# A change to a kernel

A Trainium2 kernel in Tile for eight cores. Each change is traced through the code before it is run; then its result is given, and at the end why.

## The inputs

From the reference program:

~~~python
D_MODEL = 1024
BATCH = 1
SEQ = 1024
DEPTH = 2
GRID_W = 64
N_EVEN = (DEPTH + 1) // 2
N_ODD = DEPTH // 2
EPS = 1e-6
DA_HEADS = 4
DA_HEAD_DIM = 64
DA_WIDTH = DA_HEADS * 2 * DA_HEAD_DIM
Q_BLOCK = 128
T5_BUCKETS = 32
T5_MAX_DIST = 128
LRU_WIDTH = D_MODEL // 2
LRU_BLOCKS = 8
LRU_BLOCK = LRU_WIDTH // LRU_BLOCKS
CONV_W = 4
CONV_PAD = (2, 1)
LRU_C = 8.0
EVEN_IN = 4 * DA_WIDTH + 2 * LRU_WIDTH
EVEN_MIX = DA_WIDTH + LRU_WIDTH
NA_HEADS = 16
NA_HEAD_DIM = 64
NA_WIDTH = NA_HEADS * NA_HEAD_DIM
NA_WIN_R = 8
NA_WIN_C = 16
ODD_IN = 4 * NA_WIDTH
kernel_name = "hybrid_diffattn_rglru_natten_encoder"
_drawn_inputs = setup_float32
def setup_float32(seed: int = 0) -> dict:
    key = jax.random.key(0)
    ks = jax.random.split(key, 24)
    f32 = jnp.float32
    D = D_MODEL
    nrm = lambda k, shape, s: jax.random.normal(k, shape, f32) * s
    a0 = jax.random.uniform(ks[16], (N_EVEN, 2, LRU_WIDTH), f32, 0.9, 0.999)
    p0 = a0 ** (1.0 / LRU_C)
    lru_lambda = jnp.log(p0) - jnp.log1p(-p0)
    return {
        "x": nrm(ks[0], (BATCH, SEQ, D), 1.0),
        "c": nrm(ks[1], (BATCH, D), 1.0),
        "ada_w": nrm(ks[2], (DEPTH, D, 3 * D), 0.5 * D ** -0.5),
        "ada_b": nrm(ks[3], (DEPTH, 3 * D), 0.01),
        "norm_g": 1.0 + nrm(ks[4], (DEPTH, D), 0.02),
        "final_g": 1.0 + nrm(ks[5], (D,), 0.02),
        "t5_table": nrm(ks[6], (DA_HEADS, T5_BUCKETS), 0.5),
        "even_w_in": nrm(ks[7], (N_EVEN, D, EVEN_IN), D ** -0.5),
        "even_w_out": nrm(ks[8], (N_EVEN, EVEN_MIX, D), EVEN_MIX ** -0.5),
        "da_lam": nrm(ks[9], (N_EVEN, 4, DA_HEAD_DIM), 0.1),
        "da_subln_g": 1.0 + nrm(ks[10], (N_EVEN, 2 * DA_HEAD_DIM), 0.02),
        "lru_conv_w": nrm(ks[11], (N_EVEN, CONV_W, LRU_WIDTH), CONV_W ** -0.5),
        "lru_conv_b": nrm(ks[12], (N_EVEN, LRU_WIDTH), 0.01),
        "lru_w_a": nrm(ks[13], (N_EVEN, 2, LRU_BLOCKS, LRU_BLOCK, LRU_BLOCK), LRU_BLOCK ** -0.5),
        "lru_b_a": nrm(ks[14], (N_EVEN, 2, LRU_WIDTH), 0.01),
        "lru_w_x": nrm(ks[15], (N_EVEN, 2, LRU_BLOCKS, LRU_BLOCK, LRU_BLOCK), LRU_BLOCK ** -0.5),
        "lru_b_x": nrm(ks[17], (N_EVEN, 2, LRU_WIDTH), 0.01),
        "lru_lambda": lru_lambda,
        "odd_w_in": nrm(ks[18], (N_ODD, D, ODD_IN), D ** -0.5),
        "odd_w_out": nrm(ks[19], (N_ODD, NA_WIDTH, D), NA_WIDTH ** -0.5),
        "na_rpb": nrm(ks[20], (N_ODD, NA_HEADS, 2 * NA_WIN_R - 1, 2 * NA_WIN_C - 1), 0.3),
    }
def setup_float32(seed=0):
    import zlib
    import numpy as np
    out = dict(_drawn_inputs(seed))
    spreads = {}
    factors = {'norm_g': 5.652,
     't5_table': 6.088,
     'da_lam': 8.0,
     'da_subln_g': 8.0,
     'lru_conv_b': 4.292,
     'lru_b_a': 8.0,
     'lru_b_x': 8.0,
     'na_rpb': 7.455}
    for name, (base, spread) in spreads.items():
        noise = np.random.default_rng([zlib.crc32(name.encode()), seed]).standard_normal(out[name].shape)
        drawn = base * np.exp(spread * noise) if base else spread * noise
        out[name] = __import__('jax').numpy.asarray(drawn.astype(out[name].dtype))
    for name, factor in factors.items():
        out[name] = (out[name] * factor).astype(out[name].dtype)
    return out
def setup_inputs():
    return {k: jnp.asarray(v).astype(jnp.bfloat16) for k, v in setup_float32(0).items()}
~~~

## The kernel

This version passes the check below. Parts that the changes do not touch are left out, as marked.

~~~python
import numpy as np
import ml_dtypes
import concourse.bass as bass
from concourse import mybir
BF = mybir.dt.bfloat16
HF = mybir.dt.float16
F32 = mybir.dt.float32
A = mybir.AluOpType
AF = mybir.ActivationFunctionType
X = mybir.AxisListType.X
ALL = ("core_a", "core_b", "hbm")
GROUPS = [list(range(8))]
EPS = 1e-6
NEG = -1.0e30
def input_shard_spec():
    return {
        "x": (None, ALL, None),
        "ada_w": (None, None, ALL),
        "ada_b": (None, ALL),
        "lru_conv_w": (None, None, ALL),
        "lru_conv_b": (None, ALL),
        "lru_w_a": (None, None, ALL, None, None),
# ... lines 23 to 27 left out
def _bucket(rel):
    nb, max_exact = 16, 8
    n = np.abs(rel)
    nf = np.maximum(n, 1).astype(np.float32)
    large = max_exact + (
        np.log(nf / np.float32(max_exact)) / np.float32(np.log(128 / max_exact)) * np.float32(nb - max_exact)
    ).astype(np.int32)
    large = np.minimum(large, nb - 1)
    return np.where(rel > 0, nb, 0) + np.where(n < max_exact, n, large)
def _constants():
# ... lines 38 to 44 left out
    for rh in range(2):
# ... lines 46 to 55 left out
    ident = np.eye(128, dtype=np.float32)
    packed = np.concatenate([ident, ident[::-1]], axis=1)
    return onehot.astype(bf), packed.astype(np.float16), np.concatenate(masks, axis=1).astype(bf)
def kernel(tc, ins, outs):
    _body(tc, ins, outs, None)
def _body(tc, ins, outs, dbg):
    nc = tc.nc
    with (
        tc.sbuf_pool(name="sb", bufs=1) as sb,
        tc.sbuf_pool(name="wk", bufs=2) as wk,
        tc.psum_pool(name="ps", bufs=2) as ps,
        tc.tile_pool(name="dr", bufs=1, space=bass.MemoryType.DRAM) as dr,
    ):
        E = mybir.EngineType
        with tc.manual_schedule(engines={E.PE, E.Activation}):
            _emit(tc, nc, ins, outs, sb, wk, ps, dr, dbg or (lambda *a: None))
def _emit(tc, nc, ins, outs, sb, wk, ps, dr, dbg):
# ... lines 73 to 76 left out
    SYNC = mybir.DependencyInfo(mybir.DependencyClass.Sync, mybir.DependencyReason.DATA)
    def pp(shape, dt=F32, name="pp"):
        return ps.tile(shape, dt, name=name, tag="pp", bufs=2)
    def ps2(shape, dt=F32, name="S"):
        return ps.tile(shape, dt, name=name, tag="S", bufs=2)
    def ps1(shape, dt=F32, name="PT"):
        return ps.tile(shape, dt, name=name, tag="PT", bufs=2)
    def load(out, in_, gate=None, eng=None):
        d = (eng or nc.sync).dma_start(out=out, in_=in_)
        if gate is not None:
            tc.add_manual_dep(d.ins, gate.ins.name, SYNC)
        return d
    def warm(n):
        w = ps1([128, 512], name="warm")
        for _ in range(n):
            nc.tensor.matmul(w[:], lhsT=onesb[:], rhs=xrow[:, 0:512], start=True, stop=True)
    nc.scalar.preload_act_table_set("exp_and_others")
    xrow = sb.tile([128, 1024], BF, name="xrow")
    load(xrow[:], ins["x"][0])
    vra = sb.tile([30, 128], BF, name="vra")
    vrb = sb.tile([10, 128], BF, name="vrb")
    nc.vector.memset(vrb[:], 0.0)
    wab = sb.tile([128, 2, 128], BF, name="wab")
    nc.vector.memset(wab[:], 0.0)
    load(vra[0:8, :], ins["c"][0].rearrange("(r f) -> r f", f=128), eng=nc.scalar)
    pk = sb.tile([128, 256], HF, name="pk")
    load(pk[:], pk_d[:, :])
    ident = pk[:, 0:128]
    flip = pk[:, 128:256]
    ada0 = sb.tile([128, 8, 384], BF, name="ada0", tag="ada0")
# ... lines 107 to 111 left out
    dalam = sb.tile([128, 4, 64], BF, name="dalam")
# ... lines 113 to 121 left out
    W0 = sb.tile([128, 8, 640], BF, name="W0", tag="W0")
    win0 = ins["even_w_in"][0].rearrange("(k p) (j c) -> p k j c", p=128, c=512)
    def load_w0(j, gate=None):
        load(W0[:, :, j * 128:(j + 1) * 128], win0[:, :, j, bass.ds(h_sp * 128, 128)], gate)
    t5c = sb.tile([32, 1], BF, name="t5c")
    onehot = sb.tile([32, 2048], BF, name="onehot", tag="oh")
# ... lines 128 to 132 left out
    mhalf = sb.tile([128, 8], F32, name="mhalf")
    nc.vector.memset(mhalf[:], -0.5)
    ones = sb.tile([128, 128], HF, name="ones")
    nc.vector.memset(ones[:], 1.0)
    onesb = sb.tile([128, 128], BF, name="onesb")
    nc.vector.memset(onesb[:], 1.0)
    cst = sb.tile([128, 3], F32, name="cst")
    nc.vector.memset(cst[:, 0:1], 1.0)
    nc.vector.memset(cst[:, 1:2], float(np.log(0.25)))
    nc.vector.memset(cst[:, 2:3], EPS)
    xpad = sb.tile([64, 1027], HF, name="xpad")
    nc.vector.memset(xpad[:, 0:2], 0.0)
    nc.vector.memset(xpad[:, 1026:1027], 0.0)
    RP = 768
    rz = sb.tile([2, RP], BF, name="rz")
    nc.vector.memset(rz[:], 0.0)
    def rstd_col(ssq, n, cols, name):
        ms = wk.tile([128, cols], F32, name=name + "_ms", tag="rs_ms")
        nc.vector.tensor_scalar(ms[:], ssq, 1.0 / n, EPS, A.mult, A.add)
        r = wk.tile([128, cols], F32, name=name, tag="rs_r")
        nc.gpsimd.tensor_tensor(r[:], ms[:], mhalf[:, 0:cols], A.pow)
        return r
    junk = sb.tile([128, 1024], BF, name="junk")
    identb = sb.tile([128, 128], BF, name="identb")
    nc.vector.tensor_copy(identb[:], ident)
    ssq0 = wk.tile([128, 2], F32, name="ssq0")
    nc.scalar.activation(junk[:, 0:512], xrow[:, 0:512], AF.Square, accum_out=ssq0[:, 0:1])
    load(vrb[9:10, :], ins["lru_lambda"][0].rearrange("d c -> (d c)").unsqueeze(0), eng=nc.scalar)
    load(vrb[0:1, :], ins["da_subln_g"][0:1, :], eng=nc.scalar)
    load(dalam[:].rearrange("p a b -> p (a b)"),
         ins["da_lam"][:, :, :].rearrange("o a b -> o (a b)").to_broadcast([128, 256]), eng=nc.scalar)
    junk2 = sb.tile([128, 512], BF, name="junk2")
    nc.vector.tensor_tensor_reduce(junk2[:], xrow[:, 512:1024], xrow[:, 512:1024], 1.0, 0.0, A.mult, A.add,
                                   accum_out=ssq0[:, 1:2])
    sst = wk.tile([128, 1], F32, name="sst")
    nc.vector.tensor_tensor(sst[:], ssq0[:, 0:1], ssq0[:, 1:2], A.add)
    r0 = rstd_col(sst[:], 1024, 1, "rstd0")
    pv = pp([128, 30], BF, name="pv")
    nc.tensor.transpose(pv[:], vra[:], identb[0:30, 0:30])
    vc = sb.tile([128, 30], F32, name="vc")
    nc.vector.tensor_copy(vc[:], pv[:])
    th = wk.tile([128, 8], F32, name="th")
    nc.scalar.activation(th[:], vc[:, 0:8], AF.Tanh, scale=0.5)
    xh = sb.tile([128, 1024], HF, name="xh", tag="xh")
    for q in range(2):
        nc.vector.tensor_scalar(xh[:, q * 512:(q + 1) * 512], xrow[:, q * 512:(q + 1) * 512], r0[:], None, A.mult)
    cact = sb.tile([128, 8, 2], BF, name="cact")
    def c_act():
        nc.vector.scalar_tensor_tensor(th[:], th[:], 1.0, vc[:, 0:8], A.add, A.mult)
        nc.vector.tensor_scalar(th[:], th[:], 0.5, None, A.mult)
        nc.vector.tensor_copy(cact[:, :, 0], th[:])
        nc.vector.tensor_tensor(cact[:, :, 1], th[:], cact[:, :, 0], A.subtract)
    def mods_mm(l, ada):
        pm = pp([128, 3, 2], name="pm")
        for b in range(3):
            for k in range(8):
                nc.tensor.matmul(pm[:, b, :], lhsT=ada[:, k, b * 128:(b + 1) * 128], rhs=cact[:, k, :],
                                 start=(k == 0), stop=(k == 7))
        mod = sb.tile([128, 3], F32, name=f"mod{l}")
        nc.vector.tensor_tensor(mod[:], pm[:, :, 0], vc[:, 24 + 3 * l:27 + 3 * l], A.add)
        nc.vector.tensor_tensor(mod[:], pm[:, :, 1], mod[:], A.add)
        return mod
    def amul_of(l, modall):
        mf = modall[:].rearrange("p a b -> p (a b)")
        amul = sb.tile([128, 8], F32, name=f"amul{l}")
        nc.vector.scalar_tensor_tensor(amul[:], mf[:, 8:16], 1.0, vc[:, 8 + 8 * l:16 + 8 * l], A.add, A.mult)
        return mf, amul
    hs0 = sb.tile([128, 2, 8, 64], HF, name="hs0", tag="hs")
    hT = sb.tile([128, 2, 8, 512], HF, name="hT", tag="hbuf")
    modall0 = sb.tile([128, 8, 3], F32, name="modall0")
    with tc.collective(replica_groups=GROUPS, shared_outs=[hT[:], modall0[:]], sems=3) as cc:
        xps = []
        for q in range(2):
            xp = pp([128, 4, 128], HF, name="xhT")
            for k in range(4):
                kk = 4 * q + k
                nc.tensor.transpose(xp[:, k, :], xh[:, kk * 128:(kk + 1) * 128], ident)
            xps.append(xp)
        for c in range(2):
            for q in range(2):
                dst = hs0[:, c, 4 * q:4 * q + 4, :].rearrange("p k (r t) -> p k r t", r=2)
                src = xps[q][:].rearrange("p k (r c t) -> p c k r t", r=2, c=2)[:, c]
                if q == 0:
                    sent = nc.vector.tensor_copy(dst, src)
                else:
                    nc.scalar.copy(dst, src)
        c_act()
        def bc(c):
            return cc.remote_dma_broadcast_einops(hT[:, c], hs0[:, c].rearrange("p k t -> p (k t)"), remote_sem=cc.sems[c],
                                                  repeat="R p f -> S p R f")
        incs = [bc(0)]
        mod0 = mods_mm(0, ada0)
        inc2 = cc.remote_dma_broadcast_einops(modall0[:], mod0[:], remote_sem=cc.sems[2], repeat="R p f -> S p R f")
        incs.append(bc(1))
        cc.wait_inc(cc.sems[0], incs[0], acquire=[hT[:, 0]])
        cc.wait_inc(cc.sems[2], inc2, acquire=[modall0[:]])
        cc.wait_inc(cc.sems[1], incs[1], acquire=[hT[:, 1]])
    load_w0(0, sent)
    for d in range(2):
        sl = slice(d * 64, (d + 1) * 64)
        load(wab[sl, 0, sl], ins["lru_w_a"][0, d, 0])
        load(wab[sl, 1, sl], ins["lru_w_x"][0, d, 0])
    pvb = ps1([128, 10], BF, name="pvb")
    nc.tensor.transpose(pvb[:], vrb[:], identb[0:10, 0:10])
    vb = sb.tile([128, 10], F32, name="vb")
    nc.vector.tensor_copy(vb[:], pvb[:])
    ls = wk.tile([128, 2], F32, name="ls")
    for d in range(2):
        nc.vector.tensor_tensor_reduce(junk[:, 0:64], dalam[:, 2 * d, :], dalam[:, 2 * d + 1, :], 1.0, 0.0, A.mult, A.add,
                                       accum_out=ls[:, d:d + 1])
    hb = sb.tile([128, 2], F32, name="hb")
    nc.vector.tensor_scalar(hb[:], vb[:, 7:9], 0.5, None, A.mult)
    subl = sb.tile([128, 1], F32, name="subl")
    nc.vector.tensor_scalar(subl[:], vb[:, 0:1], 0.4, None, A.mult)
    dw = sb.tile([64, 4, 64], HF, name="dw")
    for j in range(4):
        nc.vector.tensor_scalar(dw[:, j, :], ident[0:64, 0:64], vb[0:64, 2 + j:3 + j], None, A.mult)
    nc.scalar.preload_act_table_set("natural_log_exp_and_others")
    le = wk.tile([128, 2], F32, name="le")
    nc.scalar.activation(le[:], ls[:], AF.Exp)
    spa = wk.tile([128, 1], F32, name="spa")
    nc.vector.tensor_scalar(spa[:], vb[:, 9:10], -1.0, None, A.mult)
    nc.vector.tensor_tensor(spa[:], spa[:], vb[:, 9:10], A.min)
    spt = wk.tile([128, 1], F32, name="spt")
    nc.scalar.activation(spt[:], spa[:], AF.Exp)
    spl = wk.tile([128, 1], F32, name="spl")
    nc.scalar.activation(spl[:], spt[:], AF.Ln, bias=cst[:, 0:1])
    nc.scalar.preload_act_table_set("exp_and_others")
    neglam = sb.tile([128, 1], F32, name="neglam")
    nc.vector.scalar_tensor_tensor(neglam[:], le[:, 1:2], -0.2, le[:, 0:1], A.add, A.subtract)
    spm = wk.tile([128, 1], F32, name="spm")
    nc.vector.tensor_scalar(spm[:], vb[:, 9:10], 0.0, None, A.min)
    sp4 = sb.tile([128, 2], F32, name="sp4")
    nc.vector.tensor_tensor(spl[:], spl[:], spm[:], A.subtract)
    nc.vector.tensor_scalar(sp4[:, 0:1], spl[:], -4.0, None, A.mult)
    nc.vector.tensor_scalar(sp4[:, 1:2], spl[:], -8.0, None, A.mult)
    pt5 = ps1([128, 16], name="pt5")
    for q in range(16):
        nc.tensor.matmul(pt5[:, q:q + 1], lhsT=onehot[:, q::16], rhs=t5c[:], start=True, stop=True)
    trow = sb.tile([128, 16], BF, name="trow")
    nc.vector.tensor_copy(trow[:], pt5[:])
    td = dr.tile([1, 2112], BF, name="td")
# ... lines 275 to 278 left out
    xT = sb.tile([128, 8, 128], BF, name="xT")
    nc.scalar.copy(xT[:], xTp[:])
    warm(8)
    mf0, amul0 = amul_of(0, modall0)
    aff = []
    def affine(c):
        for k in range(8):
            t = hT[:, c, :, k * 64:(k + 1) * 64]
            aff.append(nc.vector.tensor_scalar(t, t, amul0[:, k:k + 1], mf0[:, k:k + 1], A.mult, A.add))
    def proj(c, wsl, tag=pp):
        p = tag([128, 512], name="pj")
        for k in range(8):
            nc.tensor.matmul(p[:].rearrange("p (r t) -> p r t", t=64), lhsT=W0[:, k, wsl],
                             rhs=hT[:, c, :, k * 64:(k + 1) * 64], start=(k == 0), stop=(k == 7))
        return p
    pid_pe = nc.tensor.partition_id()
    m_pe = pid_pe % 2
    hTm = hT[:].rearrange("p c r (k m t) -> p c r k m t", m=2, t=32)
    def proj_m(c, wsl, tag=pp):
        p = tag([128, 256], name="pj")
        for k in range(8):
            nc.tensor.matmul(p[:].rearrange("p (r t) -> p r t", t=32), lhsT=W0[:, k, wsl],
                             rhs=hTm[:, c, :, k, bass.ds(m_pe, 1), :], start=(k == 0), stop=(k == 7))
        return p
    kT = sb.tile([128, 16, 2, 32], HF, name="kT")
    vT = sb.tile([128, 16, 2, 32], HF, name="vT")
    qT = sb.tile([128, 4, 128], HF, name="qT")
    sga = sb.tile([128, 512], HF, name="sga")
    tga = sb.tile([128, 512], F32, name="tga", tag="tga")
    sgb = sb.tile([128, 16, 2, 32], HF, name="sgb")
    tgb = sb.tile([128, 16, 2, 32], F32, name="tgb", tag="ta")
    def proj_k(c):
        p = proj(c, slice(128, 256))
        nc.scalar.copy(kT[:, :, c, :], p[:].rearrange("p (r t) -> p r t", t=32))
    def proj_v(c):
        p = proj(c, slice(256, 384))
        nc.vector.tensor_copy(vT[:, :, c, :], p[:].rearrange("p (r t) -> p r t", t=32))
    def proj_q(c):
        p = proj_m(c, slice(0, 128))
        nc.vector.tensor_scalar(qT[:, 2 * c:2 * c + 2, ::-1], p[:].rearrange("p (b i) -> p b i", i=128), 0.125, None, A.mult)
    def proj_ga(c):
        sl = slice(c * 256, (c + 1) * 256)
        p = proj_m(c, slice(384, 512))
        nc.scalar.activation(tga[:, sl], p[:], AF.Tanh, scale=0.5)
        nc.vector.scalar_tensor_tensor(sga[:, sl], tga[:, sl], 1.0, p[:], A.add, A.mult)
    def proj_xg(c):
        p = proj(c, slice(512, 640))
        pr = p[:].rearrange("p (r t) -> p r t", t=32)
        nc.vector.tensor_copy(xpad[:, 2:1026].rearrange("p (r c t) -> p r c t", c=2, t=32)[:, :, c, :], pr[0:64])
        nc.scalar.activation(tgb[64:128, :, c, :], pr[64:128], AF.Tanh, scale=0.5)
        nc.vector.scalar_tensor_tensor(sgb[64:128, :, c, :], tgb[64:128, :, c, :], 1.0, pr[64:128], A.add, A.mult)
    st = {}
    def att_S(b):
        tiles = []
        for mm in range(2):
            S = ps2([128, 1024])
            lo, hi = mm * 64, (mm + 1) * 64
            for n in range(2):
                nc.tensor.matmul(S[:, n * 512:(n + 1) * 512], lhsT=qT[lo:hi, b, :],
                                 rhs=kT[lo:hi].rearrange("p a b c -> p (a b c)")[:, n * 512:(n + 1) * 512],
                                 start=True, stop=True)
            tiles.append(S)
        st[b] = dict(S=tiles, nS=[], nmx=[], P=[], sm=[], D=[])
        for mm in range(2):
            nS = wk.tile([128, 1024], F32, name="nS", tag="nS")
            nmx = wk.tile([128, 1], F32, name="nmx", tag="nmx", bufs=4)
            x0 = 544 - 512 * (b % 2) - 32 * (b // 2)
            nc.vector.tensor_tensor_reduce(nS[:], tiles[mm][:], G[:, x0:x0 + 1024], -1.0, 3.0e38, A.add, A.min,
                                           accum_out=nmx[:])
            st[b]["nS"].append(nS)
            st[b]["nmx"].append(nmx)
    def att_exp(b, mm):
        P = wk.tile([128, 1024], HF, name="P", tag="P", bufs=4)
        sm = wk.tile([128, 1], F32, name="sm", tag="sm", bufs=4)
        nc.scalar.activation(P[:], st[b]["nS"][mm][:], AF.Exp, bias=st[b]["nmx"][mm][:], scale=-1.0, accum_out=sm[:])
        rr = wk.tile([128, 1], F32, name="rr", tag="rr", bufs=4)
        nc.vector.reciprocal(rr[:], sm[:])
        D = wk.tile([128, 128], HF, name="D", tag="D", bufs=4)
        if mm == 0:
            nc.vector.tensor_scalar(D[:], flip, rr[:], None, A.mult)
        else:
            nc.vector.tensor_scalar(D[:], flip, rr[:], neglam[:], A.mult, A.mult)
        st[b]["P"].append(P)
        st[b]["D"].append(D)
    def att_PT(b):
        PT = wk.tile([128, 8, 128], HF, name="PTs", tag="PTs", bufs=3)
        for q in range(2):
            pt = ps1([128, 4, 128], name="pt")
            for j in range(4):
                kb = 4 * q + j
                for mm in range(2):
                    nc.tensor.matmul(pt[:, j, :], lhsT=st[b]["P"][mm][:, kb * 128:(kb + 1) * 128], rhs=st[b]["D"][mm][:],
                                     start=(mm == 0), stop=(mm == 1))
            if q == 0:
                nc.scalar.copy(PT[:, 0:4, :], pt[:])
            else:
                nc.vector.tensor_copy(PT[:, 4:8, :], pt[:])
        st[b]["PT"] = PT
    def att_AV(b):
        O = pp([128, 128], name="O")
        for kb in range(8):
            nc.tensor.matmul(O[:], lhsT=st[b]["PT"][:, kb, :], rhs=V[:, kb, :], start=(kb == 0), stop=(kb == 7))
        st[b]["O"] = O
    def att_norm(b):
        O = st[b]["O"]
        osq = wk.tile([128, 128], F32, name="osq")
        oss = wk.tile([128, 1], F32, name="oss")
        nc.scalar.activation(osq[:], O[:], AF.Square, accum_out=oss[:])
        nc.scalar.activation(oss[:], oss[:], AF.Ln, bias=cst[:, 2:3], scale=1.0 / 128)
        nc.scalar.activation(oss[:], oss[:], AF.Exp, scale=-0.5)
        On = wk.tile([128, 128], HF, name="On")
        nc.scalar.mul(On[:], O[:], oss[:])
        st[b]["On"] = On
    def att_out(b):
        OT = pp([128, 128], HF, name="OT")
        nc.tensor.transpose(OT[:], st[b]["On"][:], ident)
        c, g = b // 2, b % 2
        nc.vector.scalar_tensor_tensor(asends[c][:, 4 * g:4 * g + 4, :].rearrange("p a b -> p (a b)"), OT[:], subl[:],
                                       sga[:, b * 128:(b + 1) * 128], A.mult, A.mult)
    asends = [sb.tile([128, 8, 32], HF, name=f"asend{c}") for c in range(2)]
    G = sb.tile([128, 1568], BF, name="G")
    for j in range(4):
        load(G[32 * j:32 * (j + 1), :], bass.AP(td[:].tensor, 64 + 128 * j, [[1, 32], [1, 1568]]))
    load(rz[:, 132:132 + 465], ins["na_rpb"][0].rearrange("h a b -> h (a b)")[bass.ds(pid_sp * 2, 2), :])
    rpd = dr.tile([2, RP], BF, name="rpd")
    affine(0)
    proj_k(0)
    proj_xg(0)
    proj_q(0)
    affine(1)
    gate = aff[8]
    load_w0(3, gate)
    load_w0(2, gate)
    load(rpd[:], rz[:])
    ada1 = sb.tile([128, 8, 384], BF, name="ada1", tag="ada1")
    load(ada1[:], ins["ada_w"][1].rearrange("(k p) f -> p k f", p=128), gate)
    wo0b = sb.tile([128, 4, 1024], BF, name="wo0b")
    wb_src = ins["even_w_out"][0, 512:1024, :].rearrange("(r two p) f -> two p r f", p=64, two=2)
    load(wo0b[64:128], wb_src[0], gate)
    load(wo0b[0:64], wb_src[1], gate)
    wo0a = sb.tile([128, 4, 1024], BF, name="wo0a", tag="ada0")
    load(wo0a[:], ins["even_w_out"][0, 0:512, :].rearrange("(h p) f -> p h f", p=128), gate)
    G1 = sb.tile([128, 2, 500], BF, name="G1")
    mk = sb.tile([128, 1920], BF, name="mk", tag="oh")
    load(mk[:], mk_d[:, :], gate)
    fgb = sb.tile([128, 512], BF, name="fgb")
    for n in range(2):
        load(fgb[64 * n:64 * n + 64, :], ins["final_g"][512 * n:512 * n + 512].unsqueeze(0).to_broadcast([64, 512]), gate)
    for rl in range(8):
        load(G1[16 * rl:16 * rl + 16], bass.AP(rpd[:].tensor, 31 * rl, [[1, 16], [RP, 2], [1, 500]]))
    proj_xg(1)
    proj_k(1)
    xc = sb.tile([128, 1024], HF, name="xc")
    for n in range(2):
        p = ps1([128, 512], name="pcv")
        for j in range(4):
            nc.tensor.matmul(p[0:64, :], lhsT=dw[:, j, :], rhs=xpad[:, n * 512 + j:n * 512 + j + 512],
# ... lines 436 to 439 left out
            nc.tensor.matmul(p[64:128, :], lhsT=dw[:, j, :], rhs=rev, start=(j == 0), stop=(j == 3))
        nc.scalar.activation(xc[:, n * 512:(n + 1) * 512], p[:], AF.Identity, bias=vb[:, 1:2])
    proj_q(1)
    att_S(0)
    ta = sb.tile([128, 1024], F32, name="ta", tag="ta")
    tx = sb.tile([128, 1024], F32, name="tx", tag="tx")
    for n in range(2):
        sl = slice(n * 512, (n + 1) * 512)
        p = ps1([128, 512], name="pz")
        nc.tensor.matmul(p[:], lhsT=wab[:, 0, :], rhs=xc[:, sl], start=True, stop=True)
        nc.scalar.activation(ta[:, sl], p[:], AF.Tanh, bias=hb[:, 0:1], scale=0.5)
        p = ps1([128, 512], name="pz")
        nc.tensor.matmul(p[:], lhsT=wab[:, 1, :], rhs=xc[:, sl], start=True, stop=True)
        nc.scalar.activation(tx[:, sl], p[:], AF.Tanh, bias=hb[:, 1:2], scale=0.5)
    att_exp(0, 0)
    att_exp(0, 1)
    aa = sb.tile([128, 1024], F32, name="aa", tag="aa")
    nc.scalar.activation(aa[:], ta[:], AF.Exp, bias=sp4[:, 0:1], scale=sp4[:, 0:1])
    a2 = sb.tile([128, 1024], F32, name="a2", tag="sq")
    nc.scalar.activation(a2[:], ta[:], AF.Exp, bias=sp4[:, 1:2], scale=sp4[:, 1:2])
    nc.vector.tensor_scalar(a2[:], a2[:], 0.9999999, None, A.min)
    uu = sb.tile([128, 1024], F32, name="uu", tag="uu")
    nc.vector.scalar_tensor_tensor(uu[:], tx[:], 1.0, xc[:], A.add, A.mult)
    proj_ga(0)
    proj_ga(1)
    att_S(1)
    nc.scalar.preload_act_table_set("natural_log_exp_and_others")
    mu = sb.tile([128, 1024], F32, name="mu", tag="mu")
    nc.scalar.activation(mu[:], a2[:], AF.Ln, bias=cst[:, 0:1], scale=-1.0)
    nc.scalar.activation(mu[:], mu[:], AF.Exp, bias=cst[:, 1:2], scale=0.5)
    nc.vector.tensor_tensor(uu[:], uu[:], mu[:], A.mult)
    hh = sb.tile([128, 1024], HF, name="hh")
    nc.vector.tensor_tensor_scan(hh[:], aa[:], uu[:], 0.0, A.mult, A.add)
    att_exp(1, 0)
    proj_v(0)
    att_PT(0)
    att_exp(1, 1)
    proj_v(1)
    V = sb.tile([128, 8, 128], HF, name="V")
    vp = ps1([128, 8, 128], HF, name="vp")
    vTf = vT[:].rearrange("p a b c -> p (a b c)")
    for r in range(8):
        nc.tensor.transpose(vp[:, r, :], vTf[:, r * 128:(r + 1) * 128], ident)
    nc.vector.tensor_copy(V[:], vp[:])
    att_S(2)
    att_exp(2, 0)
    att_PT(1)
    att_exp(2, 1)
    att_AV(0)
    att_norm(0)
    att_S(3)
    att_AV(1)
    att_norm(1)
    bsend = sb.tile([128, 1024], HF, name="bsend")
    mixb = sb.tile([128, 8, 128], HF, name="mixb")
    mixas = [sb.tile([128, 8, 32], HF, name=f"mixa{c}") for c in range(2)]
    modall1 = sb.tile([128, 8, 3], F32, name="modall1")
    mixc = sb.tile([128, 4, 128], HF, name="mixc")
    W1 = sb.tile([128, 8, 4, 128], BF, name="W1", tag="ada1")
    win1 = ins["odd_w_in"][0].rearrange("(k p) (j c) -> p k j c", p=128, c=1024)
    x1T = sb.tile([128, 2, 8, 64], F32, name="x1T", tag="sq")
    x1b = sb.tile([128, 2, 8, 64], HF, name="x1b", tag="xh")
    hs1 = sb.tile([128, 2, 8, 64], HF, name="hs1", tag="hs")
    h1 = sb.tile([128, 2, 8, 512], HF, name="h1", tag="hbuf")
    wo1 = []
    def lru_tail():
        for n in range(2):
            p = pp([128, 512], name="ph")
            nc.tensor.matmul(p[64:128, :], lhsT=ident[:, 0:64], rhs=hh[:, n * 512:(n + 1) * 512], start=True, stop=False)
            s0 = 1023 - n * 512
            src = hh[:, s0 - 511:s0 + 1]
            rev = bass.AP(src.tensor, src.offset + 511, [src.ap[0], [-1, 512]])
            nc.tensor.matmul(p[64:128, :], lhsT=ident[:, 64:128], rhs=rev, start=False, stop=True)
            nc.vector.tensor_tensor(bsend[64:128, n * 512:(n + 1) * 512], p[64:128, :],
                                    sgb[64:128].rearrange("p a b c -> p (a b c)")[:, n * 512:(n + 1) * 512], A.mult)
    with tc.collective(replica_groups=GROUPS, shared_outs=[mixb[64:128], mixas[0][:], mixas[1][:], modall1[:], h1[:]],
                       sems=6) as cc:
        lru_tail()
        inc = cc.remote_dma_broadcast_einops(mixb[64:128], bsend[64:128].rearrange("p (s f) -> p s f", s=8),
                                             remote_sem=cc.sems[0], rearrange="R p S f -> S p R f")
        cc.wait_inc(cc.sems[0], inc, acquire=[mixb[64:128]])
        mb_src = mixb[64:128].rearrange("p (r two) f -> p two r f", two=2)
        load(mixc[0:64], mb_src[:, 1])
        nc.vector.tensor_copy(mixc[64:128], mb_src[:, 0])
        mixcv = mixc[:].rearrange("p r (a c t) -> p r c a t", a=2, c=2)
        def send_a(c):
            i = cc.remote_dma_broadcast_einops(mixas[c][:], asends[c][:], remote_sem=cc.sems[1 + c], rearrange="R p S f -> S p R f")
            cc.wait_inc(cc.sems[1 + c], i, acquire=[mixas[c][:]])
        def l0_out(c):
            yT = pp([128, 8, 64], name="yT")
            for blk in range(8):
                for r in range(4):
                    nc.tensor.matmul(yT[:, blk, :].rearrange("p (a t) -> p a t", a=2), lhsT=wo0b[:, r, blk * 128:(blk + 1) * 128],
                                     rhs=mixcv[:, r, c], start=(blk == 0 and r == 0), stop=False, skip_group_check=True)
            for blk in range(8):
                for h in range(4):
                    nc.tensor.matmul(yT[:, blk, :], lhsT=wo0a[:, h, blk * 128:(blk + 1) * 128],
                                     rhs=mixas[c][:, 2 * h:2 * h + 2, :].rearrange("p a b -> p (a b)"),
                                     start=False, stop=(h == 3), skip_group_check=True)
                nc.vector.scalar_tensor_tensor(x1T[:, c, blk, :].rearrange("p (a t) -> p a t", a=2),
                                               yT[:, blk, :].rearrange("p (a t) -> p a t", a=2), mf0[:, 16 + blk:17 + blk],
                                               xT[:, blk, :].rearrange("p (a c t) -> p c a t", a=2, c=2)[:, c], A.mult, A.add)
            sqs = wk.tile([128, 8, 64], BF, name="sqs")
            for q in range(2):
                nc.scalar.activation(sqs[:, 4 * q:4 * q + 4], x1T[:, c, 4 * q:4 * q + 4], AF.Square)
            pss = pp([128, 64], name="pss")
            for blk in range(8):
                nc.tensor.matmul(pss[:], lhsT=onesb[:], rhs=sqs[:, blk, :], start=(blk == 0), stop=(blk == 7))
            rb = wk.tile([128, 64], F32, name="rb")
            nc.scalar.activation(rb[:], pss[:], AF.Ln, bias=cst[:, 2:3], scale=1.0 / 1024)
            nc.scalar.activation(rb[:], rb[:], AF.Exp, scale=-0.5)
            for k in range(8):
                nc.vector.scalar_tensor_tensor(hs1[:, c, k, :], x1T[:, c, k, :], amul1[:, k:k + 1], rb[:], A.mult, A.mult)
            i = cc.remote_dma_broadcast_einops(h1[:, c], hs1[:, c].rearrange("p k t -> p (k t)"), remote_sem=cc.sems[4 + c],
                                               repeat="R p f -> S p R f")
            cc.wait_inc(cc.sems[4 + c], i, acquire=[h1[:, c]])
        att_exp(3, 0)
        mod1 = mods_mm(1, ada1)
        inc2 = cc.remote_dma_broadcast_einops(modall1[:], mod1[:], remote_sem=cc.sems[3], repeat="R p f -> S p R f")
        cc.wait_inc(cc.sems[3], inc2, acquire=[modall1[:]])
        att_out(0)
        att_out(1)
        send_a(0)
        dbg("asend0", asends[0][:])
        att_exp(3, 1)
        att_PT(2)
        att_AV(2)
        att_norm(2)
        att_PT(3)
        mf1, amul1 = amul_of(1, modall1)
        for j in (1, 0, 2, 3):
            load(W1[:, :, j, :], win1[:, :, j, bass.ds(pid_sp * 128, 128)])
        wo1h = []
        for q, t in enumerate(("W0", "wo1b")):
            w = sb.tile([128, 4, 1024], BF, name=f"wo1{q}", tag=t)
            load(w[:], ins["odd_w_out"][0, q * 512:(q + 1) * 512, :].rearrange("(r p) f -> p r f", p=128), gate)
            wo1h.append(w)
        wo1 = [wo1h[r // 4][:, r % 4, :] for r in range(8)]
        att_AV(3)
        att_norm(3)
        att_out(2)
        l0_out(0)
        att_out(3)
        send_a(1)
        sh1 = sb.tile([128, 8, 2], HF, name="sh1")
        nc.vector.tensor_copy(sh1[:, :, 0], mf1[:, 0:8])
        nc.vector.tensor_tensor(sh1[:, :, 1], mf1[:, 0:8], sh1[:, :, 0], A.subtract)
        pb = ps1([128, 4, 2], name="pb")
        for j in range(4):
            for k in range(8):
                nc.tensor.matmul(pb[:, j, :], lhsT=W1[:, k, j, :], rhs=sh1[:, k, :], start=(k == 0), stop=(k == 7))
        bj = sb.tile([128, 6], F32, name="bj")
        nc.vector.tensor_copy(bj[:, 0:4], pb[:, :, 0])
        nc.vector.tensor_tensor(bj[:, 0:4], pb[:, :, 1], bj[:, 0:4], A.add)
        nc.vector.tensor_scalar(bj[:, 4:5], bj[:, 0:1], 0.125, None, A.mult)
        nc.vector.tensor_scalar(bj[:, 5:6], bj[:, 3:4], 0.5, None, A.mult)
        l0_out(1)
        dbg("asend1", asends[1][:])
        dbg("bsend", bsend[64:128])
        dbg("x1T", x1T[:])
    nc.scalar.preload_act_table_set("exp_and_others")
    dg = sb.tile([128, 8, 128], HF, name="dg", tag="xh2")
    for k in range(8):
        nc.vector.tensor_scalar(dg[:, k, :], ident, mf1[:, 16 + k:17 + k], None, A.mult)
    gb = sb.tile([128, 1024], BF, name="gb")
    for n in range(2):
        p = ps1([128, 512], name="pg")
        nc.tensor.matmul(p[:], lhsT=ones[:], rhs=dg[:, 4 * n:4 * n + 4, :].rearrange("p a b -> p (a b)"), start=True, stop=True)
        nc.scalar.copy(gb[:, n * 512:(n + 1) * 512], p[:])
    q1 = sb.tile([128, 4, 256], HF, name="q1")
    k1 = sb.tile([128, 16, 2, 32], HF, name="k1")
    v1 = sb.tile([128, 16, 2, 32], HF, name="v1")
    sg1 = sb.tile([128, 16, 2, 32], HF, name="sg1")
    tg1 = sb.tile([128, 16, 2, 32], F32, name="tg1", tag="tx")
    def proj1(c, j):
        p = pp([128, 512], name="pj1")
        for k in range(8):
            nc.tensor.matmul(p[:].rearrange("p (r t) -> p r t", t=64), lhsT=W1[:, k, j, :],
                             rhs=h1[:, c, :, k * 64:(k + 1) * 64], start=(k == 0), stop=(k == 7))
        pr = p[:].rearrange("p (r t) -> p r t", t=32)
        if j == 0:
            q1b = q1[:]
            q1r = bass.AP(q1b.tensor, q1b.offset + 512 * c + 255, [q1b.ap[0], [-16, 16], [256, 2], [-1, 16]])
            nc.scalar.activation(q1r, pr.rearrange("p r (b t) -> p r b t", t=16), AF.Identity, bias=bj[:, 4:5], scale=0.125)
        elif j == 1:
            nc.scalar.activation(k1[:, :, c, :], pr, AF.Identity, bias=bj[:, 1:2])
        elif j == 2:
            nc.vector.tensor_scalar(v1[:, :, c, :], pr, bj[:, 2:3], None, A.add)
        else:
            nc.scalar.activation(tg1[:, :, c, :], pr, AF.Tanh, bias=bj[:, 5:6], scale=0.5)
            nc.gpsimd.tensor_scalar(tg1[:, :, c, :], tg1[:, :, c, :], 1.0, None, A.add)
            nc.vector.scalar_tensor_tensor(sg1[:, :, c, :], pr, bj[:, 3:4], tg1[:, :, c, :], A.add, A.mult)
    Bm = [[[None] * 3 for _ in range(2)] for _ in range(2)]
    def mask(hh_, rh, ty):
        c0, w = ((8, 24), (0, 32), (0, 24))[ty]
        mo = rh * 960 + (0, 288, 672)[ty]
        bt = sb.tile([128, 12, w], BF, name=f"bm{hh_}{rh}{ty}")
        y0 = 124 - 124 * rh + c0
        src = G1[:, hh_, y0:y0 + 372 - 31 + w]
        src = bass.AP(src.tensor, src.offset, [src.ap[0], [31, 12], [1, w]])
        nc.vector.tensor_tensor(bt[:], src, mk[:, mo:mo + 12 * w].rearrange("p (a b) -> p a b", b=w), A.add)
        Bm[hh_][rh][ty] = bt
    proj1(0, 1)
    proj1(0, 0)
    proj1(0, 2)
    proj1(0, 3)
    for ty in range(3):
        for rh in range(2):
            mask(0, rh, ty)
            mask(1, rh, ty)
    proj1(1, 1)
    proj1(1, 0)
    proj1(1, 2)
    for c in range(2):
        nc.scalar.copy(x1b[:, c], x1T[:, c])
    for r in range(8):
        nc.vector.tensor_tensor(wo1[r], wo1[r], gb[:], A.mult)
# ... lines 657 to 660 left out
    wins = [(0, 24), (8, 32), (24, 32), (40, 24)]
    tiles = [(rh, cb) for cb in range(4) for rh in range(2)]
    nsends = [sb.tile([128, 16, 32], HF, name=f"nsend{c}") for c in range(2)]
    V1 = sb.tile([128, 16, 128], HF, name="V1", tag="aa")
    s1 = {}
    def na_S(i):
        rh, cb = tiles[i]
        w0, w = wins[cb]
        S = ps2([128, 2, 512], name="S1")
        for hd in range(2):
            lo, hi = hd * 64, (hd + 1) * 64
            nc.tensor.matmul(S[:, hd, 0:12 * w], lhsT=q1[lo:hi, cb, (1 - rh) * 128:(2 - rh) * 128],
                             rhs=k1g[lo:hi, 4 * rh:4 * rh + 12, w0:w0 + w], start=True, stop=True)
        s1[i] = dict(S=S, P=[], D=[])
    def na_soft(i):
        rh, cb = tiles[i]
        n = 12 * wins[cb][1]
        ty = (0, 1, 1, 2)[cb]
        S = s1[i]["S"]
        for hd in range(2):
            nS = wk.tile([128, 384], F32, name="nS1", tag="nS")
            nmx = wk.tile([128, 1], F32, name="nmx1", tag="nmx", bufs=4)
            nc.vector.tensor_tensor_reduce(nS[:, 0:n], S[:, hd, 0:n], Bm[hd][rh][ty][:].rearrange("p a b -> p (a b)"),
                                           -1.0, 3.0e38, A.add, A.min, accum_out=nmx[:])
            P = wk.tile([128, 384], HF, name="P1", tag="P", bufs=4)
            sm = wk.tile([128, 1], F32, name="sm1", tag="sm", bufs=4)
            nc.scalar.activation(P[:, 0:n], nS[:, 0:n], AF.Exp, bias=nmx[:], scale=-1.0, accum_out=sm[:])
            rr = wk.tile([128, 1], F32, name="rr1", tag="rr", bufs=4)
            nc.vector.reciprocal(rr[:], sm[:])
            D = wk.tile([128, 128], HF, name="D1", tag="D", bufs=4)
# ... lines 691 to 693 left out
    def na_PT(i):
        rh, cb = tiles[i]
        ck = 4 * wins[cb][1]
        s1[i]["PT"] = []
        for hd in range(2):
# ... lines 699 to 702 left out
            PT = wk.tile([128, 3, 128], HF, name="PT1", tag="PTs", bufs=3)
# ... lines 704 to 708 left out
    def na_AV(i):
        rh, cb = tiles[i]
        ck = 4 * wins[cb][1]
        O = pp([128, 128], name="O1")
        for hd in range(2):
            lo, hi = hd * 64, (hd + 1) * 64
            for j in range(3):
                nc.tensor.matmul(O[lo:hi, :], lhsT=V1[0:ck, cb * 4 + rh + j, lo:hi], rhs=s1[i]["PT"][hd][0:ck, j, :],
                                 start=(j == 0), stop=(j == 2))
        cc0 = 16 * (cb % 2)
        nc.vector.tensor_tensor(nsends[cb // 2][:, 8 * rh:8 * rh + 8, cc0:cc0 + 16], O[:].rearrange("p (r c) -> p r c", c=16),
                                sg1g[:, 8 * rh:8 * rh + 8, 16 * cb:16 * cb + 16], A.mult)
    def v_rows(cb):
        w0, w = wins[cb]
        vw = sb.tile([128, 16, w], HF, name=f"vw{cb}")
        nc.vector.tensor_copy(vw[:], v1g[:, :, w0:w0 + w])
        vps = pp([128, 4, 128], HF, name="vps")
        for rg in range(4):
            nc.tensor.transpose(vps[0:4 * w, rg, :], vw[:, 4 * rg:4 * rg + 4, :].rearrange("p a b -> p (a b)"), ident)
        nc.scalar.copy(V1[0:4 * w, cb * 4:cb * 4 + 4, :], vps[0:4 * w])
    pair = sb.tile([128, 128], F32, name="pair")
    for n in range(2):
        nc.vector.tensor_tensor(pair[:, 64 * n:64 * n + 64], ident[:, 0:64], ident[:, 64:128], A.add)
    mixns = [sb.tile([128, 8, 64], HF, name=f"mixn{c}") for c in range(2)]
    every = sb.tile([128, 2, 8, 512], BF, name="every", tag="hbuf")
    ov = outs[0][0].rearrange("(r a c t) (n f) -> c n a t r f", r=8, a=2, c=2, n=2)
    with tc.collective(replica_groups=GROUPS, shared_outs=[mixns[0][:], mixns[1][:], every[:]], sems=4) as cc:
        def send_n(c):
            i = cc.remote_dma_broadcast_einops(mixns[c][:], nsends[c][:].rearrange("p (s a) c -> p s (a c)", s=8),
                                               remote_sem=cc.sems[c], rearrange="R p S f -> S p R f")
            cc.wait_inc(cc.sems[c], i, acquire=[mixns[c][:]])
        def out_mm(c, p2):
            for n in range(2):
                for j in range(4):
                    nc.tensor.matmul(p2[64 * n:64 * n + 64, j * 128:(j + 1) * 128], lhsT=x1b[:, c, 4 * n + j, :], rhs=ident,
                                     start=(j == 0), stop=False, skip_group_check=True)
            for r in range(8):
                for n in range(2):
                    nc.tensor.matmul(p2[64 * n:64 * n + 64, :], lhsT=mixns[c][:, r, :], rhs=wo1[r][:, n * 512:(n + 1) * 512],
                                     start=False, stop=(r == 7), skip_group_check=True)
        def out_norm(c, p2):
            fs = wk.tile([128, 1], F32, name="fs")
# ... lines 751 to 754 left out
            ob = sb.tile([128, 512], BF, name=f"ob{c}")
            nc.vector.scalar_tensor_tensor(ob[:], p2[:], rf[:], fgb[:], A.mult, A.mult)
            i = cc.remote_dma_broadcast_einops(every[:, c], ob[:], remote_sem=cc.sems[2 + c], repeat="R p f -> S p R f")
            cc.wait_inc(cc.sems[2 + c], i, acquire=[every[:, c]])
            for q in range(4):
                n, a = q // 2, q % 2
# ... lines 761 to 802 left out
~~~

## The check

Each version is built for the chip and then run in the instruction-level simulator with its race detector on. The run must end, and the outputs must be finite and agree with the reference within bounds. A version can fail by a data race, a semaphore race, a deadlock, NaN or inf, wrong values, a read of memory that it has not written, or a refusal by the build. The simulator fills memory that was never written with NaN and refuses most reads of bytes that still belong to an earlier tile. Tile gives a tile its slot at its first write; tiles of one tag take their slots in the order in which the code first writes them, while other ready work may be reordered; a deadlock over slots is found when the kernel is built. The race detector takes semaphore waits and drains, with what follows from them, as order. Queue order serves between TensorE's matmuls and transposes, except in the row-tile case below; on another engine it does not order a compute instruction's write after an earlier compute instruction's read, whatever the distance. It also counts as data races, when nothing orders them, two engines on one PSUM bank and 32-partition quadrant, reads included; two matmuls from different row tiles of one tiling mode into one bank and quadrant; and two Pool instructions in which different Q7 cores both read or both write the same 16 partitions, the cores being counted from each operand's start partition. A wait on an engine's compute instruction covers its earlier compute instructions. Most reads of SBUF or PSUM bytes last written under another tensor's name are refused, padding included.

## Change 1, to the kernel above

~~~diff
--- before.py
+++ after.py
@@ -183,7 +183,7 @@
         nc.vector.tensor_copy(cact[:, :, 0], th[:])
         nc.vector.tensor_tensor(cact[:, :, 1], th[:], cact[:, :, 0], A.subtract)
     def mods_mm(l, ada):
-        pm = pp([128, 3, 2], name="pm")
+        pm = (pp if l == 0 else ps1)([128, 3, 2], name="pm")
         for b in range(3):
             for k in range(8):
                 nc.tensor.matmul(pm[:, b, :], lhsT=ada[:, k, b * 128:(b + 1) * 128], rhs=cact[:, k, :],
@@ -228,6 +228,7 @@
         cc.wait_inc(cc.sems[2], inc2, acquire=[modall0[:]])
         cc.wait_inc(cc.sems[1], incs[1], acquire=[hT[:, 1]])
     load_w0(0, sent)
+    load_w0(3, sent)
     for d in range(2):
         sl = slice(d * 64, (d + 1) * 64)
         load(wab[sl, 0, sl], ins["lru_w_a"][0, d, 0])
@@ -405,9 +406,9 @@
     proj_k(0)
     proj_xg(0)
     proj_q(0)
+    proj_ga(0)
     affine(1)
     gate = aff[8]
-    load_w0(3, gate)
     load_w0(2, gate)
     load(rpd[:], rz[:])
     ada1 = sb.tile([128, 8, 384], BF, name="ada1", tag="ada1")
@@ -451,6 +452,8 @@
         p = ps1([128, 512], name="pz")
         nc.tensor.matmul(p[:], lhsT=wab[:, 1, :], rhs=xc[:, sl], start=True, stop=True)
         nc.scalar.activation(tx[:, sl], p[:], AF.Tanh, bias=hb[:, 1:2], scale=0.5)
+    proj_ga(1)
+    mod1 = mods_mm(1, ada1)
     att_exp(0, 0)
     att_exp(0, 1)
     aa = sb.tile([128, 1024], F32, name="aa", tag="aa")
@@ -460,8 +463,6 @@
     nc.vector.tensor_scalar(a2[:], a2[:], 0.9999999, None, A.min)
     uu = sb.tile([128, 1024], F32, name="uu", tag="uu")
     nc.vector.scalar_tensor_tensor(uu[:], tx[:], 1.0, xc[:], A.add, A.mult)
-    proj_ga(0)
-    proj_ga(1)
     att_S(1)
     nc.scalar.preload_act_table_set("natural_log_exp_and_others")
     mu = sb.tile([128, 1024], F32, name="mu", tag="mu")
@@ -481,15 +482,6 @@
     for r in range(8):
         nc.tensor.transpose(vp[:, r, :], vTf[:, r * 128:(r + 1) * 128], ident)
     nc.vector.tensor_copy(V[:], vp[:])
-    att_S(2)
-    att_exp(2, 0)
-    att_PT(1)
-    att_exp(2, 1)
-    att_AV(0)
-    att_norm(0)
-    att_S(3)
-    att_AV(1)
-    att_norm(1)
     bsend = sb.tile([128, 1024], HF, name="bsend")
     mixb = sb.tile([128, 8, 128], HF, name="mixb")
     mixas = [sb.tile([128, 8, 32], HF, name=f"mixa{c}") for c in range(2)]
@@ -514,13 +506,67 @@
                                     sgb[64:128].rearrange("p a b c -> p (a b c)")[:, n * 512:(n + 1) * 512], A.mult)
     with tc.collective(replica_groups=GROUPS, shared_outs=[mixb[64:128], mixas[0][:], mixas[1][:], modall1[:], h1[:]],
                        sems=6) as cc:
+        att_S(2)
+        att_exp(2, 0)
         lru_tail()
         inc = cc.remote_dma_broadcast_einops(mixb[64:128], bsend[64:128].rearrange("p (s f) -> p s f", s=8),
                                              remote_sem=cc.sems[0], rearrange="R p S f -> S p R f")
         cc.wait_inc(cc.sems[0], inc, acquire=[mixb[64:128]])
         mb_src = mixb[64:128].rearrange("p (r two) f -> p two r f", two=2)
         load(mixc[0:64], mb_src[:, 1])
-        nc.vector.tensor_copy(mixc[64:128], mb_src[:, 0])
+        nc.gpsimd.tensor_copy(mixc[64:128], mb_src[:, 0])
+        mixcv = mixc[:].rearrange("p r (a c t) -> p r c a t", a=2, c=2)
+        def send_a(c):
+            i = cc.remote_dma_broadcast_einops(mixas[c][:], asends[c][:], remote_sem=cc.sems[1 + c], rearrange="R p S f -> S p R f")
+            cc.wait_inc(cc.sems[1 + c], i, acquire=[mixas[c][:]])
+        ys = {}
+        def l0_mm(c, part):
+            if part == 0:
+                ys[c] = [pp([128, 4, 64], name="yT") for _ in range(2)]
+                for blk in range(8):
+                    for r in range(4):
+                        nc.tensor.matmul(ys[c][blk // 4][:, blk % 4, :].rearrange("p (a t) -> p a t", a=2),
+                                         lhsT=wo0b[:, r, blk * 128:(blk + 1) * 128], rhs=mixcv[:, r, c],
+                                         start=(blk % 4 == 0 and r == 0), stop=False, skip_group_check=True)
+                return
+            for blk in range(8):
+                y = ys[c][blk // 4][:, blk % 4, :]
+                for h in range(4):
+                    nc.tensor.matmul(y, lhsT=wo0a[:, h, blk * 128:(blk + 1) * 128],
+                                     rhs=mixas[c][:, 2 * h:2 * h + 2, :].rearrange("p a b -> p (a b)"),
+                                     start=False, stop=(h == 3), skip_group_check=True)
+            for blk in range(8):
+                y = ys[c][blk // 4][:, blk % 4, :]
+                nc.vector.scalar_tensor_tensor(x1T[:, c, blk, :].rearrange("p (a t) -> p a t", a=2),
+                                               y.rearrange("p (a t) -> p a t", a=2), mf0[:, 16 + blk:17 + blk],
+                                               xT[:, blk, :].rearrange("p (a c t) -> p c a t", a=2, c=2)[:, c], A.mult, A.add)
+        sqss = {}
+        def l0_sq(c):
+            sqss[c] = wk.tile([128, 8, 64], BF, name="sqs")
+            for q in range(2):
+                nc.scalar.activation(sqss[c][:, 4 * q:4 * q + 4], x1T[:, c, 4 * q:4 * q + 4], AF.Square)
+        def l0_fin(c):
+            pss = ps1([128, 64], name="pss")
+            for blk in range(8):
+                nc.tensor.matmul(pss[:], lhsT=onesb[:], rhs=sqss[c][:, blk, :], start=(blk == 0), stop=(blk == 7))
+            rb = wk.tile([128, 64], F32, name="rb")
+            nc.scalar.activation(rb[:], pss[:], AF.Ln, bias=cst[:, 2:3], scale=1.0 / 1024)
+            nc.scalar.activation(rb[:], rb[:], AF.Exp, scale=-0.5)
+            for k in range(8):
+                last = nc.vector.scalar_tensor_tensor(hs1[:, c, k, :], x1T[:, c, k, :], amul1[:, k:k + 1], rb[:], A.mult, A.mult)
+            i = cc.remote_dma_broadcast_einops(h1[:, c], hs1[:, c].rearrange("p k t -> p (k t)"), remote_sem=cc.sems[4 + c],
+                                               repeat="R p f -> S p R f")
+            cc.wait_inc(cc.sems[4 + c], i, acquire=[h1[:, c]])
+            return last
+        att_S(2)
+        att_exp(2, 0)
+        lru_tail()
+        inc = cc.remote_dma_broadcast_einops(mixb[64:128], bsend[64:128].rearrange("p (s f) -> p s f", s=8),
+                                             remote_sem=cc.sems[0], rearrange="R p S f -> S p R f")
+        cc.wait_inc(cc.sems[0], inc, acquire=[mixb[64:128]])
+        mb_src = mixb[64:128].rearrange("p (r two) f -> p two r f", two=2)
+        load(mixc[0:64], mb_src[:, 1])
+        nc.gpsimd.tensor_copy(mixc[64:128], mb_src[:, 0])
         mixcv = mixc[:].rearrange("p r (a c t) -> p r c a t", a=2, c=2)
         def send_a(c):
             i = cc.remote_dma_broadcast_einops(mixas[c][:], asends[c][:], remote_sem=cc.sems[1 + c], rearrange="R p S f -> S p R f")
@@ -553,8 +599,14 @@
             i = cc.remote_dma_broadcast_einops(h1[:, c], hs1[:, c].rearrange("p k t -> p (k t)"), remote_sem=cc.sems[4 + c],
                                                repeat="R p f -> S p R f")
             cc.wait_inc(cc.sems[4 + c], i, acquire=[h1[:, c]])
+        att_PT(1)
+        att_exp(2, 1)
+        att_AV(0)
+        att_norm(0)
+        att_S(3)
+        att_AV(1)
+        att_norm(1)
         att_exp(3, 0)
-        mod1 = mods_mm(1, ada1)
         inc2 = cc.remote_dma_broadcast_einops(modall1[:], mod1[:], remote_sem=cc.sems[3], repeat="R p f -> S p R f")
         cc.wait_inc(cc.sems[3], inc2, acquire=[modall1[:]])
         att_out(0)
@@ -575,12 +627,15 @@
             load(w[:], ins["odd_w_out"][0, q * 512:(q + 1) * 512, :].rearrange("(r p) f -> p r f", p=128), gate)
             wo1h.append(w)
         wo1 = [wo1h[r // 4][:, r % 4, :] for r in range(8)]
+        l0_mm(0, 0)
+        l0_mm(0, 1)
         att_AV(3)
         att_norm(3)
         att_out(2)
-        l0_out(0)
+        l0_sq(0)
         att_out(3)
         send_a(1)
+        l0_fin(0)
         sh1 = sb.tile([128, 8, 2], HF, name="sh1")
         nc.vector.tensor_copy(sh1[:, :, 0], mf1[:, 0:8])
         nc.vector.tensor_tensor(sh1[:, :, 1], mf1[:, 0:8], sh1[:, :, 0], A.subtract)
@@ -593,14 +648,18 @@
         nc.vector.tensor_tensor(bj[:, 0:4], pb[:, :, 1], bj[:, 0:4], A.add)
         nc.vector.tensor_scalar(bj[:, 4:5], bj[:, 0:1], 0.125, None, A.mult)
         nc.vector.tensor_scalar(bj[:, 5:6], bj[:, 3:4], 0.5, None, A.mult)
-        l0_out(1)
+        l0_mm(1, 0)
+        l0_mm(1, 1)
+        l0_sq(1)
+        fin = l0_fin(1)
         dbg("asend1", asends[1][:])
         dbg("bsend", bsend[64:128])
         dbg("x1T", x1T[:])
     nc.scalar.preload_act_table_set("exp_and_others")
     dg = sb.tile([128, 8, 128], HF, name="dg", tag="xh2")
-    for k in range(8):
-        nc.vector.tensor_scalar(dg[:, k, :], ident, mf1[:, 16 + k:17 + k], None, A.mult)
+    with tc.issue_after(fin.ins):
+        for k in range(8):
+            nc.vector.tensor_scalar(dg[:, k, :], ident, mf1[:, 16 + k:17 + k], None, A.mult)
     gb = sb.tile([128, 1024], BF, name="gb")
     for n in range(2):
         p = ps1([128, 512], name="pg")
@@ -643,10 +702,11 @@
     proj1(0, 0)
     proj1(0, 2)
     proj1(0, 3)
-    for ty in range(3):
-        for rh in range(2):
-            mask(0, rh, ty)
-            mask(1, rh, ty)
+    with tc.issue_after(fin.ins):
+        for ty in range(3):
+            for rh in range(2):
+                mask(0, rh, ty)
+                mask(1, rh, ty)
     proj1(1, 1)
     proj1(1, 0)
     proj1(1, 2)
~~~

### Trace

1. The hunks in order.
 - `mods_mm`: `pm` moves from tag "pp" to tag "PT" for l=1.
 - `load_w0(3, sent)` is issued earlier (W0 columns 384:512) and its gated copy is removed.
 - `proj_ga(0)` moves ahead of `affine(1)`. `proj_ga(1)` and `mods_mm(1, ada1)` move behind the pz loop.
 - Seven attention steps and two `att_S` calls leave the space before the second collective.
 - Inside that collective: `att_S(2)`, `att_exp(2,0)`, `lru_tail()`, a broadcast on `cc.sems[0]`, its wait, and the two mixc writes (the upper one now on Pool). Then `l0_mm`, `l0_sq` and `l0_fin` are defined. Then the same `att_S(2)` to mixc sequence appears a second time.
 - The old `l0_out` stays defined and is no longer called.
 - The remaining attention steps follow, and `mod1 = mods_mm` leaves this place.
 - `l0_out(0)` and `l0_out(1)` become split calls. `fin` is kept, and dg and the masks are issued after it.

2. `pm` in PT. The tile is 24 bytes per partition, so one bank. The tag has two slots, and earlier pz tiles are freed by their Tanh. pm is freed by the two Vector adds. `cact` and `vc` were written in the first collective or before it. `ada1` is loaded before the call, and W1, which shares its tag, is first written much later. mod1 is an own sb tile read by the later broadcast. Closed.

3. W0 columns 384:512. Who writes them before `proj_ga(0)` reads them? `load_w0(3, sent)` fills `W0[:, :, 384:512]`, all 8 k. The slice read is `slice(384, 512)`. `hT[:, 0]` has been through `affine(0)`. `proj_ga(1)` comes after `affine(1)`. Both Tanh calls run with `exp_and_others` loaded, before the preload of the log set. Closed.

4. Slots of the attention tiles, with the sequence present twice. P has four: P00, P01, P10 and P11 fill them. `att_PT(0)` frees the first two. The first `att_exp(2,0)` takes one, and that tile has no reader, because the second `att_S(2)` replaces `st[2]`. The second `att_exp(2,0)` takes the other. `att_PT(1)` then frees P10 and P11 before `att_exp(2,1)`. nS has two slots: in the first round `nS[0]` is read by the exp and `nS[1]` by nothing, so both are free for the second round. S has two tiles of two banks, each freed by its Vector reduce. No cycle arises. Appending to `st[2]["P"]` starts from an empty list, so `att_PT(2)` reads the second round's P and D. Closed.

5. PSUM "pp" around the split calls. `l0_mm(0,0)` takes both slots, `ys[0][0]` and `ys[0][1]`, each 4*64*4 = 1024 bytes in its own bank. O of b=2 was freed by `att_norm(2)`. `start` is true at blk 0 and at blk 4 with r=0, the first matmul of each bank. Blocks 1 to 3 find clear bits and overwrite, then r=1..3 accumulate. The PSUM page of the Trainium skill gives this as a working idiom: `first_mm` only on the first matmul in the bank. `l0_mm(0,1)` needs `mixas[0]`, whose `send_a(0)` stands earlier. The eight Vector ops free both slots before `att_AV(3)` takes one. In the second call, `send_a(1)` precedes `l0_mm(1,1)`. Closed.

6. `nc.gpsimd.tensor_copy(mixc[64:128], mb_src[:, 0])`. Both operands are SBUF, on partitions 64 to 127, so the Pool engine may access them. The source is a local tile whose access follows the acquire. Closed for one round.

7. The twofold broadcast. The first round is `inc = cc.remote_dma_broadcast_einops(mixb[64:128], bsend..., remote_sem=cc.sems[0], ...)`, then `cc.wait_inc(cc.sems[0], inc, acquire=[mixb[64:128]])`. The second round names the same destination, the same source and the same `cc.sems[0]`. Can a peer's second-round increment reach a core whose first wait is still open?
 Take cores A, B and C. Each expects contributions from eight senders in round one. B has seven, with C's outstanding. For its second send A needs the source bytes of bsend free (its own first send over), the second `lru_tail` done and, of its peers' sends, at most, its own first wait passed. That last wait proves C's data landed in A. It says nothing about C's data in B, nor about B having waited. The DMA page of the Trainium skill says that two DMAs in flight sharing one semaphore can let a wait pass before the earlier one has landed, and that nothing orders DMAs across engines. A's second increments can therefore complete B's first count in place of C's.

8. Does a printed line tie A's second send to B's first wait? `send_a`, modall1 and h1 use sems 1, 2, 3, 4 and 5, and all their waits follow the second round. Nothing sent back by B lies between the rounds. The collective's ready signals are for `shared_outs`, and the `with` is entered once. Whether the builder adds a handshake per send is not visible. In the other collectives each semaphore carries one broadcast and each destination region is sent once, so no second handshake is used there. The suspicion stays open as a fault.

9. The same lack of order on the data. A's second send rewrites A's part of B's `mixb[64:128]` while B reads it through `load(mixc[0:64], mb_src[:, 1])` and the Pool copy. B's local dependencies order B's own reads, but not A's remote write against them. This is a data race by the same missing edge. The values in both rounds are equal, since lru_tail recomputes the same bsend, so wrong numbers would not show it.

10. Correction to a possible reading of step 7: locally the second lru_tail writes `bsend` after the first send has read it, and Tile tracks that dependency. The fault is only between cores.

11. The tail. `fin` is the last Vector instruction of `l0_fin(1)`. The dg and mask ops are queued behind it on the same engine, and none of them feeds it, so no cycle. `pss` moves to tag PT, is read by the Ln and freed. `sqss[c]` is written by `l0_sq` before each `l0_fin`. Closed.

12. Weighing. Slots, banks, operands and first writes close. The repeated round on `cc.sems[0]` leaves unordered pairs, among them second-round increments against the first wait, and second-round writes against the first reads of mixb. The wait comes first in each core's program, ahead of the reads that depend on it, so the semaphore race ranks first and the data race on mixb is a close second. A refusal by the builder, or a hidden handshake that clears both, is less likely. The forecast is a semaphore race.

Verdict before the run: it fails with a semaphore race (chance of passing: 9 in 100).

### Result

The version failed with a data race.

~~~text
concourse.bass_interp.WorkerRaceCondition: Worker process crashed during simulation: 1 (exit code 1), 2 (exit code 1), 3 (exit code 1), 4 (exit code 1), 5 (exit code 1), 6 (exit code 1), 7 (exit code 1), 8 (exit code 1)
Worker 1 raised bass_rust.RaceCondition: Multi-core race on mixb_647: prior op issued by core 0, current op issued by core 3 (detected on core 0)
WRITE(mixb_647) without proper synchronization with prior op READ(mixb_647) that updates DMAHW2_88 to 112, but this WRITE only waited on DMAHW2_88 >= 80. The prior op is SDMA packets on HWDGE queue of SP (qSPDynamicHW) engines 0,1,2,3,4,5,6,7,8,9,10,11,12,13,14,15 (#44 on engine 0).
Prior Instruction I-688 :  SP DMACopy wait:S[DMAHW2_88]>=96 out=[dt.float16@mixc_651_set:[[512, 64], [128, 4], [1, 128]]] in=[dt.float16@mixb_647_set+65664:[[1024, 64], [256, 4], [1, 128]]] queue=qSPDynamicHW mode=Copy oob_is_err=True cce_op=AluOpType.bypass single_packet=False ant_dge_precooked=False  update:S[DMAHW2_88]+=16 layer=timed_kernel
Current Instruction I-717 :  PL RemoteDMABroadcastHostgenTriggerAnt wait:S[Pool_88]>=2 out=[dt.float16@mixb_647_set+65536:[[1024, 64], [1, 1024]]] in=[dt.float16@bsend_646_set+65536:[[1024, 64], [1, 1024]]] contiguous_bytes=256 remote_sem=104 remote_sem_name=collective_3_88 local_sem_update=SyncUpdate(sync_type='semaphore', id=131, ant_name='DMAHOSTGEN2_88', update_mode='sem-add-imm', update_value=16, update_reg=None) src_stride_d=256 src_stride_i=262144 src_stride_j=0 dst_stride_s=256 dst_stride_i=262144 dst_stride_j=0 dim_i=64 dim_j=1 dst_shared=False cce=0 cce_dtype=0 replica_group_size=8 p [cut]
Prior Instruction Traceback:
File "kernel.py", line 60, in kernel
_body(tc, ins, outs, None)
File "kernel.py", line 71, in _body
_emit(tc, nc, ins, outs, sb, wk, ps, dr, dbg or (lambda *a: None))
File "kernel.py", line 516, in _emit
load(mixc[0:64], mb_src[:, 1])
File "kernel.py", line 85, 
~~~

## Trying a fix

Step 9 found it: core 3's second-round write I-717 into core 0's mixb_647 is unordered after core 0's read I-688, the load at line 516, which brings DMAHW2_88 to 112 against the 80 waited for. A repair must leave one round; the repeat recomputes equal values.

~~~diff
--- before.py
+++ after.py
@@ -559,13 +559,4 @@
             cc.wait_inc(cc.sems[4 + c], i, acquire=[h1[:, c]])
             return last
-        att_S(2)
-        att_exp(2, 0)
-        lru_tail()
-        inc = cc.remote_dma_broadcast_einops(mixb[64:128], bsend[64:128].rearrange("p (s f) -> p s f", s=8),
-                                             remote_sem=cc.sems[0], rearrange="R p S f -> S p R f")
-        cc.wait_inc(cc.sems[0], inc, acquire=[mixb[64:128]])
-        mb_src = mixb[64:128].rearrange("p (r two) f -> p two r f", two=2)
-        load(mixc[0:64], mb_src[:, 1])
-        nc.gpsimd.tensor_copy(mixc[64:128], mb_src[:, 0])
         mixcv = mixc[:].rearrange("p r (a c t) -> p r c a t", a=2, c=2)
         def send_a(c):
~~~

With the second round gone, mixb receives one broadcast and cc.sems[0] one announced count of 16, so neither the remote write against the load nor a second increment against the first wait remains. The early Pool copy, the split l0 calls and the moved attention steps stay. P, nS and S need fewer slots than before. The remaining risk is a fault in those moved parts that the early stop hid; their slots and banks close on paper. Chance of passing: 88 in 100.

The patched version passed the check.

The run confirms that one round passes the check; the patched version was not run on a chip. The patch cures the fault and gives up only the repeated round; the other moves stay, none tested alone. "A repair must leave one round" is too strong: a second buffer with its own semaphore would also separate the rounds. "P, nS and S need fewer slots than before" holds only for the number of tiles that take a slot: the slot counts of the tags are unchanged. The repeated `mixcv` and `send_a` definitions and the uncalled `l0_out` stay and could go too.

## Why change 1 failed

By the rule in the message, a remote write needs order after the receiver's earlier read, and a receiver's declared count gives its senders none. Before the change a single push filled `mixb`, so no later write met the read. In the failing version the count after both rounds is 32, and the second mixc writes follow it.

On a chip this repetition would leave the same values, and only the checker objects.

The trace in hindsight. Step 12 ranked the reported pair second because "The wait comes first in each core's program, ahead of the reads". That is no ground for the ranking, and the forecast of a semaphore race was wrong. `cc.wait_inc(cc.sems[0], inc, acquire=[mixb[64:128]])` executes nothing; it gates later accesses to the buffer.

Step 7's mixing of increments stays possible in the failing version, but the message reports only the data race. Its statement that core A needs "at most, its own first wait passed" named no instruction. The likely one is the first `nc.gpsimd.tensor_copy(mixc[64:128], mb_src[:, 0])`, ahead of the second trigger on the Pool queue. Neither point orders the receiver's load before the peer's write.

Step 9 noted equal values but did not add that the second total protects the final mixc. The patched version has neither fault, since it sends once on `cc.sems[0]`.

To carry over. When an edit duplicates a broadcast into a buffer inside one collective, look for a message from each receiver, sent after its read, that orders the second push. The receiver's own declared count gives the sender no such order, even when the bytes are equal.
